# A change to a kernel

A Trainium2 kernel in Tile for eight cores. Each change is traced through the code before it is run; then its result is given, and at the end why.

## The inputs

From the reference program:

~~~python
D_MODEL = 1024
BATCH = 1
SEQ = 1024
DEPTH = 1
N_MIXERS = 4
GROUP_WIDTH = D_MODEL // N_MIXERS
N_HEADS = 4
HEAD_DIM = GROUP_WIDTH // N_HEADS
CHUNK = 64
CONV_WIDTH = 4
GLA_RANK = 16
GLA_TAU = 16.0
ROPE_BASE = 10000.0
N_GROUPS = 4
EXPERTS_PER_GROUP = 4
N_EXPERTS = N_GROUPS * EXPERTS_PER_GROUP
TOP_K = 2
D_EXPERT = D_MODEL // 2
ALPHA = (2 * DEPTH) ** 0.25
BETA = (8 * DEPTH) ** -0.25
LN_EPS = 1e-5
NORM_EPS = 1e-6
W = GROUP_WIDTH
IN_SPLITS = (W, W, W, W, W, W, W, W, N_HEADS, N_HEADS, W, W, W, W, GLA_RANK, W, W, W, W)
IN_DIM = 16 * W + 2 * N_HEADS + GLA_RANK
kernel_name = "hybrid_parallel_mixer_moe_block"
_first_inputs = setup_float32
_narrow_inputs = setup_float32
~~~

The reference program's inputs, by name, type and shape, before any split over the cores:

~~~text
x: bfloat16 [1, 1024, 1024]
c: bfloat16 [1, 1024]
ada_w: bfloat16 [1, 1024, 6144]
ada_b: bfloat16 [1, 6144]
w_in: bfloat16 [1, 1024, 4120]
mlstm_conv: bfloat16 [1, 4, 512]
mlstm_gate_b: bfloat16 [1, 8]
gla_w2: bfloat16 [1, 16, 256]
gla_b2: bfloat16 [1, 256]
hgrn_lb: bfloat16 [1, 256]
ret_norm: bfloat16 [1, 256]
mlstm_norm: bfloat16 [1, 256]
gla_norm: bfloat16 [1, 256]
hgrn_norm: bfloat16 [1, 256]
w_out: bfloat16 [1, 1024, 1024]
ln1_g: bfloat16 [1, 1024]
ln1_b: bfloat16 [1, 1024]
router_w: bfloat16 [1024, 16]
router_b: bfloat16 [16]
exp_w1: bfloat16 [1, 16, 1024, 512]
exp_w3: bfloat16 [1, 16, 1024, 512]
exp_w2: bfloat16 [1, 16, 512, 1024]
ln2_g: bfloat16 [1, 1024]
ln2_b: bfloat16 [1, 1024]
~~~

## The kernel

This version passes the check below. Parts that the changes do not touch are left out, as marked.

~~~python
import numpy as np
import ml_dtypes
import concourse.bass as bass
from concourse import mybir
from concourse.kernels.custom_comms.mesh import tile_mesh_allgather_device, tile_mesh_alltoall_device, tile_mesh_einops_device
BF = mybir.dt.bfloat16
F32 = mybir.dt.float32
U16 = mybir.dt.uint16
OP = mybir.AluOpType
AF = mybir.ActivationFunctionType
AX = mybir.AxisListType
G8 = [list(range(8))]
ALPHA = 2.0 ** 0.25
ALL = ("core_a", "core_b", "hbm")
HEAD = ("core_a", "core_b")
def input_shard_spec():
    return {
        "ada_w": (None, None, ALL),
        "ada_b": (None, ALL),
        "gla_w2": (None, None, HEAD),
        "gla_b2": (None, HEAD),
        "ret_norm": (None, HEAD),
        "mlstm_norm": (None, HEAD),
        "gla_norm": (None, HEAD),
        "hgrn_norm": (None, HEAD),
        "exp_w1": (None, None, None, ALL),
# ... lines 27 to 32 stand in the diff
    t["ident"] = np.eye(128, dtype=np.float32).astype(bf)
    j = np.arange(128)[:, None]
    i = np.arange(128)[None, :]
    m = ((j // 16 == i // 16) & (j <= i)).astype(np.uint16)
    t["maskb"] = np.tile(m, (1, 4))
    bo = np.zeros((128, 128), np.float32)
    bo[:64, :64] = 1 / 64
    bo[64:, 64:] = 1 / 64
    t["blk"] = bo.astype(bf)
    t["cenm"] = (np.eye(128) - bo).astype(bf)
    al = np.float32(ALPHA) * np.eye(128, dtype=np.float32)
    ahi = al.astype(bf)
    t["alid"] = np.stack([ahi, (al - ahi.astype(np.float32)).astype(bf)], 1)
    perm = np.zeros((128, 128), np.float32)
# ... lines 47 to 50 left out
    t["perm"] = perm.astype(bf)
# ... lines 52 to 54 left out
    t["dret"] = np.stack([np.where(ii >= jj, np.exp(g * np.maximum(ii - jj, 0)), 0) / 8 for g in lg]).astype(bf)
    t["cm"] = np.where(ii >= jj, 0.0, -1e30).astype(np.float32)
    tok = np.arange(4)[None, :] * 128 + np.arange(128)[:, None]
    t["wret"] = np.stack([np.exp(g * (511 - tok)) for g in lg]).astype(np.float32)
    qr = np.zeros((8, 64, 512), np.float32)
    for r in range(8):
        qr[r] = (np.exp(lg[r // 2] * np.arange(1, 513)) / 8)[None, :]
    t["qret"] = qr.astype(bf)
    inv = 10000.0 ** (-np.arange(0, 64, 2, dtype=np.float32) / 64)
    pos = np.arange(1024, dtype=np.float32)
    ang = (pos[:, None] * inv[None, :].astype(np.float32)).astype(np.float32)
    c = np.cos(ang).T
    s = np.sin(ang).T
    c4 = np.tile(c, (4, 1))
    s4 = np.tile(s, (4, 1))
    t["cs"] = np.stack([np.stack([c4[:, h * 512:(h + 1) * 512], s4[:, h * 512:(h + 1) * 512]], 1) for h in range(2)]).astype(bf)
    per = np.zeros((8, 128, 12), np.float32)
# ... lines 72 to 78 left out
    p = np.arange(128)
    for r in range(8):
        per[r, :, 5] = 64 * (8 * (p // 64) + r)
    per[:, :, 6] = p % 64
    per[:, :, 7] = 1.0
    for r in range(8):
        per[r, :, 8] = 128 * r + 64 * (p // 64)
    t["tri"] = (p[:, None] < p[None, :]).astype(np.float32).astype(bf)
# ... lines 87 to 92 stand in the diff
    i_ = 0
    for nb in (4, 2, 1):
        for c in range(nb):
            sel[(p % (8 // nb)) * nb + c, i_, p] = 1
            i_ += 1
    t["sel"] = sel.astype(bf)
    t["per"] = per
    pk = {}
    pk["ident"] = t.pop("ident")
# ... lines 102 to 108 stand in the diff
    return t
def kernel(tc, ins, outs):
    nc = tc.nc
    out = outs[0]
    pid = nc.partition_id()
    head = pid // 2
    half = pid % 2
    V, S, P, T = nc.vector, nc.scalar, nc.gpsimd, nc.tensor
    tb = {k: nc.inline_tensor(v, name="tb_" + k) for k, v in _tables().items()}
    def act(o, i, f, bias=None, scale=None):
        kw = {}
        if bias is not None:
            kw["bias"] = bias
        if scale is not None:
            kw["scale"] = scale
        return S.activation(o, i, f, **kw)
    def mm(o, l, r, start, stop, sk=False):
        return T.matmul(o, l, r, start=start, stop=stop, skip_group_check=sk)
    def after(a, b):
        tc.add_manual_dep(a.ins, b.ins.name, mybir.DependencyInfo(mybir.DependencyClass.NoSync, mybir.DependencyReason.DATA), reason="engine order")
    def tables(name, *prev):
        t = S.preload_act_table_set(name)
        for p_ in prev:
            after(t, p_)
# ... lines 133 to 135 left out
    with top:
        cst = top.enter_context(tc.sbuf_pool(name="cst", bufs=1))
        ps = top.enter_context(tc.psum_pool(name="ps", bufs=1))
        def pst(name, shape=(128, 512), dt=F32, tag="ps", bufs=4):
            return ps.tile(list(shape), dt, name=name, tag=tag, bufs=bufs)
        def load(name, shape, dt, src, eng=None, pool=None):
            x = (pool or cst).tile(list(shape), dt, name=name)
            (eng or nc.sync).dma_start(out=x[:], in_=src)
            return x
        ident = cst.tile([128, 128], BF, name="ident")
        modc = cst.tile([128, 48], F32, name="modc")
        WO = cst.tile([128, 8, 1024], BF, name="WO", tag="WO", bufs=1)
        W13 = cst.tile([128, 8, 16, 2, 64], BF, name="W13")
        RW = cst.tile([128, 8, 16], BF, name="RW")
        rbt = cst.tile([128, 16], BF, name="rbt")
        xres = cst.tile([128, 1024], BF, name="xres")
        yT = [cst.tile([128, 8, 64], BF, name="yT%d" % a) for a in range(2)]
        yR = [cst.tile([128, 8, 64], BF, name="yR%d" % a) for a in range(2)]
        with tc.sbuf_pool(name="mx", bufs=1) as mx:
            c8 = load("c8", (8, 128), BF, ins["c"][0].rearrange("(k p) -> k p", k=8), pool=mx)
            nc.sync.dma_start(out=ident[:], in_=tb["ident"][:, :])
            ada = mx.tile([128, 8, 768], BF, name="ada", tag="ada")
            for q in range(2):
                nc.sync.dma_start(out=ada[:, 4 * q:4 * q + 4, :], in_=ins["ada_w"][0, 512 * q:512 * q + 512, :].rearrange("(k p) c -> p k c", p=128))
            adb = load("adb", (6, 128), BF, ins["ada_b"][0].rearrange("(j p) -> j p", j=6), pool=mx)
            xs = mx.tile([128, 4, 1024], BF, name="xs", tag="xs")
            xv = ins["x"][0, bass.ds(half * 512, 512), :].rearrange("(n p) d -> p n d", p=128)
            nc.sync.dma_start(out=xs[:], in_=xv)
            xh = mx.tile([4, 1024], BF, name="xh")
            nc.sync.dma_start(out=xh[0:3, :], in_=ins["x"][0, bass.ds(half * 509, 3), :])
            fr = load("fr", (128, 16), F32, tb["fr"][bass.ds(pid, 1)].rearrange("o p f -> p (o f)"))
# ... lines 167 to 170 left out
            win = ins["w_in"][0].rearrange("(k p) c -> p k c", p=128)
            nc.gpsimd.dma_start(out=wl[:, :, 32:33], in_=win[:, :, bass.ds(head + 2048, 1)])
            nc.gpsimd.dma_start(out=wl[:, :, 64:65], in_=win[:, :, bass.ds(head + 2052, 1)])
            gw2 = load("gw2", (16, 64), BF, ins["gla_w2"][0], eng=nc.gpsimd, pool=mx)
            gbt = mx.tile([96, 1], BF, name="gbt")
            nc.gpsimd.dma_start(out=gbt[32:33, :], in_=ins["mlstm_gate_b"][0:1, bass.ds(head, 1)])
            nc.gpsimd.dma_start(out=gbt[64:65, :], in_=ins["mlstm_gate_b"][0:1, bass.ds(head + 4, 1)])
            colb = mx.tile([128, 4], BF, name="colb")
            nc.gpsimd.dma_start(out=colb[0:64, 0:1], in_=ins["gla_b2"][:, :].rearrange("o p -> p o"))
            for m_ in range(2):
                nc.gpsimd.dma_start(out=cwt[64 * m_:64 * m_ + 64, :],
                                    in_=ins["mlstm_conv"][0, :, bass.ds(head * 64 + 256 * m_, 64)].rearrange("k c -> c k"))
            OFF = [0, 256, 1024, 1280, 512, 1536, 768, 1792, 2056, 3096, 2312, 3352, 2568, 3608, 2824, 3864]
            wi = cst.tile([128, 8, 16, 64], BF, name="wi", tag="wiw2", bufs=1)
            nc.sync.dma_start(out=wl[:, :, 0:16], in_=win[:, :, 3080:3096])
            lnr = cst.tile([8, 4, 128], BF, name="lnr")
# ... lines 187 to 193 stand in the diff
                    nc.sync.dma_start(out=cb[:], in_=tb["cb"][:, :])
                    nc.sync.dma_start(out=rk[:], in_=tb["rk"][bass.ds(pid, 1)].rearrange("o p f -> p (o f)"))
            nc.sync.dma_start(out=fc[:], in_=tb["fc"][:, :])
            cs = rk[:, 0:1024].rearrange("p (a f) -> p a f", a=2)
            dret, qret = rk[:, 1024:1536], rk[0:64, 1536:2048]
            perm, blk, cenm, tri = (cb[:, 128 * i_:128 * i_ + 128] for i_ in range(4))
            alid = cb[:, 512:768].rearrange("p (a f) -> p a f", a=2)
            maskb = cb[:, 768:1280].bitcast(U16)
            cm, bavg, i11 = fc[:, 0:512], fc[:, 512:896].rearrange("p (a f) -> p a f", a=3), fc[:, 896:907]
            for a, n in enumerate(("ln1_g", "ln1_b", "ln2_g", "ln2_b")):
                nc.sync.dma_start(out=lnr[:, a, :], in_=ins[n][0].rearrange("(k c) -> k c", k=8))
            nc.sync.dma_start(out=colb[0:64, 1:2], in_=ins["ret_norm"][:, :].rearrange("o p -> p o"))
            nc.sync.dma_start(out=colb[64:128, 1:2], in_=ins["mlstm_norm"][:, :].rearrange("o p -> p o"))
            nc.sync.dma_start(out=colb[0:64, 2:3], in_=ins["gla_norm"][:, :].rearrange("o p -> p o"))
            nc.sync.dma_start(out=colb[64:128, 2:3], in_=ins["hgrn_norm"][:, :].rearrange("o p -> p o"))
            wov = ins["w_out"][0].rearrange("(m h d) c -> m d h c", m=4, h=4)
            for m_ in range(4):
                nc.sync.dma_start(out=WO[:].rearrange("p (h a) c -> p h a c", a=2)[64 * (m_ % 2):64 * (m_ % 2) + 64, :, m_ // 2, :], in_=wov[m_])
            nc.sync.dma_start(out=RW[:], in_=ins["router_w"][:, :].rearrange("(k p) e -> p k e", p=128))
            for k in range(8):
                for w_, n in enumerate(("exp_w1", "exp_w3")):
                    nc.sync.dma_start(out=W13[:, k, :, w_, :], in_=ins[n][0, :, 128 * k:128 * k + 128, :].rearrange("e p f -> p e f"))
            for s in range(2):
                nc.sync.dma_start(out=xres[64 * s:64 * s + 64, :], in_=ins["x"][0, bass.ds(pid * 64 + 512 * s, 64), :])
            islot = cst.tile([128, 1408], mybir.dt.int16, name="islot")
            nc.sync.dma_start(out=islot[:], in_=tb["islot"][:, :])
            nc.sync.dma_start(out=rbt[:], in_=ins["router_b"][:].partition_broadcast(128))
# ... lines 221 to 226 left out
            one1 = cst.tile([1, 128], BF, name="one1")
            V.memset(one1[:], 1.0)
            nones = cst.tile([1, 128], F32, name="nones")
            V.memset(nones[:], -1.0)
            onef = cst.tile([1, 1], F32, name="onef")
            V.memset(onef[:], 1.0)
            zrow = cst.tile([1, 512], BF, name="zrow")
            V.memset(zrow[:], 0.0)
            epsn = cst.tile([128, 1], F32, name="epsn")
            V.memset(epsn[:], 1e-6)
            epsl = cst.tile([128, 1], F32, name="epsl")
            V.memset(epsl[:], 1e-5)
# ... lines 239 to 241 left out
            ld6 = tables("natural_log_exp_and_others", act(th[:], c8[:], AF.Tanh, scale=0.5))
# ... lines 243 to 247 left out
            T.transpose(pc[:], cdb[:], ident[0:8, 0:8])
            condT = mx.tile([128, 8], BF, name="condT")
            V.tensor_copy(condT[:], pc[:])
            pm = pst("pm", (128, 6), F32, tag="acc", bufs=1)
            mm(pm[:], adb[:], ident[0:6, 0:6], True, False, True)
# ... lines 253 to 257 left out
            tile_mesh_allgather_device(tc, modc[:].rearrange("p (r j) -> p r j", r=8), mod6[:], "R p f -> S p R f", replica_groups=G8)
# ... lines 259 to 261 left out
            for k in range(8):
                pt = pst("pt", (128, 512), BF)
                for n in range(4):
                    T.transpose(pt[:, 128 * n:128 * n + 128], xs[:, n, 128 * k:128 * k + 128], ident[:])
                if k % 2:
                    V.tensor_copy(xT[:, k, :], pt[:])
                else:
                    act(xT[:, k, :], pt[:], AF.Copy)
            pth = pst("pth", (128, 8, 4), BF)
            for k in range(8):
                T.transpose(pth[:, k, 0:3], xh[0:3, 128 * k:128 * k + 128], ident[0:3, 0:3])
            hT = xT
            for k in range(8):
                if k % 3 == 2:
                    act(hT[:, k, :], xT[:, k, :], AF.Identity, bias=modc[:, k:k + 1], scale=sc1p[:, k:k + 1])
# ... lines 277 to 279 left out
            V.tensor_tensor(hh[:], pth[:, :, 0:3], sc1p[:].unsqueeze(2).to_broadcast([128, 8, 3]), OP.mult)
            V.tensor_tensor(hh[:], hh[:], modc[:, 0:8].unsqueeze(2).to_broadcast([128, 8, 3]), OP.add)
            hhb = mx.tile([128, 8, 3], BF, name="hhb")
            V.tensor_scalar(hhb[:], hh[:], per[:, 0:1], None, OP.mult)
            onesq = cst.tile([128, 128], F32, name="onesq")
            V.memset(onesq[:], 1.0)
            onesb = cst.tile([128, 128], BF, name="onesb")
# ... lines 287 to 297 left out
            for k in range(4):
                V.tensor_scalar(dgs[:, k, :], ident[:], cwf[:, k:k + 1], None, OP.mult)
# ... lines 300 to 310 left out
            act(irow[:], plr[32:33, :], AF.Identity, bias=gb[32:33, :])
            frow = mx.tile([1, 512], F32, name="frow")
            act(frow[:], plr[64:65, :], AF.Identity, bias=gb[64:65, :])
# ... lines 314 to 316 left out
            act(fe[:], fa[:], AF.Exp, scale=-1.0)
            fl = fa
            ln_a = act(fl[:], fe[:], AF.Ln, bias=onef[0:1, :])
            lfr = fa
            V.scalar_tensor_tensor(lfr[:], frow[:], 0.0, fl[:], OP.min, OP.subtract)
            Brow = frow
            V.tensor_tensor_scan(Brow[:], one1[0:1, 0:1].to_broadcast([1, 512]), lfr[:], 0.0, OP.mult, OP.add)
            arow = irow
            V.tensor_tensor(arow[:], irow[:], Brow[:], OP.subtract)
# ... lines 326 to 331 left out
            tile_mesh_allgather_device(tc, mrc[:], mex[:], "R p f -> S p R f", replica_groups=G8)
            minr = mx.tile([1, 1], F32, name="minr")
            minr_ = V.tensor_scalar(minr[:], mrc[0:1, bass.ds(head * 2, 1), 0:1].rearrange("p a b -> p (a b)"), per[0:1, 0:1], None, OP.mult)
# ... lines 335 to 338 left out
            lnf = cst.tile([8, 6, 128], BF, name="lnf")
            V.tensor_copy(lnf[:, 0:4, :], lnr[:])
            identf = cst.tile([128, 128], F32, name="identf")
            V.tensor_copy(identf[:], ident[:])
            pg2 = pst("pg2", (8, 2, 128), tag="pf", bufs=1)
            for a_ in range(2):
                T.transpose(pg2[:, a_, :], modc[:, (40, 16)[a_]:(48, 24)[a_]], identf[:])
            V.tensor_copy(lnf[:, 4:6, :], pg2[:])
            g1r = cst.tile([128, 1024], BF, name="g1r")
            for hf in range(2):
                pb = pst("pb", tag="pf", bufs=1)
# ... lines 350 to 355 stand in the diff
            act(Z[0:64, :], pz[:], AF.Identity, bias=cols[0:64, 0:1])
            pKB = proj("pKB", 10)
            act(Z[64:128, :], pKB[64:128, :], AF.Copy)
            kB = mx.tile([128, 512], F32, name="kB")
            V.tensor_copy(kB[0:64, :], pKB[0:64, :])
            za = mx.tile([128, 512], F32, name="za", tag="tB")
            act(za[:], Z[:], AF.Abs)
            act(za[:], za[:], AF.Exp, scale=-1.0)
            zl = za
            ln_b = act(zl[:], za[:], AF.Ln, bias=1.0)
            after(ln_a, ld6)
            after(ln_b, ld6)
            th_ = []
            lf = mx.tile([128, 512], F32, name="lf", tag="tC")
            V.scalar_tensor_tensor(lf[:], Z[:], 0.0, zl[:], OP.min, OP.subtract)
            ka = mx.tile([128, 512], F32, name="ka", tag="tmp", bufs=2)
            V.tensor_tensor(ka[64:128, :], lf[64:128, :], Z[64:128, :], OP.subtract)
# ... lines 373 to 378 left out
            V.tensor_tensor(E2[:].rearrange("p (c t) -> p c t", t=16), G3[:, :, 15:16].to_broadcast([128, 32, 16]), G3, OP.subtract)
            E1 = mx.tile([128, 512], F32, name="E1", tag="tA")
            V.tensor_tensor(E1[:].rearrange("p (c t) -> p c t", t=16), G3, G3[:, :, 7:8].to_broadcast([128, 32, 16]), OP.subtract)
# ... lines 382 to 388 left out
            V.tensor_tensor_scan(gcum[:], rmask[:, 1:2].to_broadcast([128, 32]), ge[:], 0.0, OP.mult, OP.add)
            V.tensor_tensor(gcum[:], gcum[:], ge[:], OP.subtract)
# ... lines 391 to 393 left out
            for nm, src, sc, bi in (("kt", E2, None, None), ("qp", E1, None, per[:, 1:2]), ("kp", E1, -1.0, None), ("qt", Gc, None, per[:, 1:2])):
                e_ = mx.tile([128, 512], F32, name="exqp", tag="tC") if nm == "qp" else src
                act(e_[:], src[:], AF.Exp, bias=bi, scale=sc)
# ... lines 397 to 401 left out
            act(qB[0:64, :], pQB[0:64, :], AF.Copy)
            tq = mx.tile([128, 512], F32, name="tq", tag="tmp", bufs=2)
            th_.append(act(tq[64:128, :], pQB[64:128, :], AF.Tanh, scale=0.5))
            after(th_[-1], ln_a)
            after(th_[-1], ln_b)
# ... lines 407 to 412 left out
            P.tensor_tensor(Qt[:], qB[:], ex["qt"][:], OP.mult)
            Qi = mx.tile([128, 512], BF, name="Qi")
            qi_ = P.tensor_tensor(Qi[:].rearrange("p (c t) -> p c t", t=16), Qt[:].rearrange("p (c t) -> p c t", t=16),
                            dcs[:].unsqueeze(2).to_broadcast([128, 32, 16]), OP.mult)
            after(qi_, minr_)
            pR = proj("pR", 0)
            rb_ = mx.tile([128, 512], BF, name="rb_", tag="Pm", bufs=2)
            act(rb_[:], pR[:], AF.Copy)
# ... lines 421 to 424 left out
            r2 = mx.tile([128, 512], BF, name="r2", tag="Pr", bufs=2)
            V.tensor_tensor(r2[:], prr[:], cs[:, 1, :], OP.mult)
            QA = mx.tile([128, 512], BF, name="QA")
            KA = mx.tile([128, 512], BF, name="KA")
            V.tensor_tensor(QA[0:64, :], r1[0:64, :], r2[0:64, :], OP.add)
            V.tensor_tensor(KA[0:64, :], r1[64:128, :], r2[64:128, :], OP.add)
# ... lines 431 to 436 left out
            act(xe[:, 3:515], pM[:], AF.Copy)
            Vt = mx.tile([128, 4, 4, 64], BF, name="Vt")
            for J in range(4):
# ... lines 440 to 443 left out
                act(Vt[:, J, :, :].rearrange("p (a b) f -> p a (b f)", a=2), pv[:], AF.Copy)
# ... lines 445 to 448 left out
            th_.append(act(tcv[:], pcv[:], AF.Tanh, scale=0.5))
            after(th_[-1], ln_a)
            after(th_[-1], ln_b)
            V.scalar_tensor_tensor(QA[64:128, :], tcv[0:64, :], 1.0, pcv[0:64, :], OP.add, OP.mult)
            V.scalar_tensor_tensor(KA[64:128, :], tcv[64:128, :], 1.0, pcv[64:128, :], OP.add, OP.mult)
            pGA = proj("pGA", 6, tag="acc", bufs=1)
            tga = mx.tile([128, 512], F32, name="tga", tag="tmp", bufs=2)
            th_.append(act(tga[:], pGA[:], AF.Tanh, scale=0.5))
            after(th_[-1], ln_a)
            after(th_[-1], ln_b)
# ... lines 459 to 461 left out
            pGB = proj("pGB", 14, tag="pf", bufs=1)
            tgb = mx.tile([128, 512], F32, name="tgb", tag="tmp", bufs=2)
            th_.append(act(tgb[:], pGB[:], AF.Tanh, scale=0.5))
            after(th_[-1], ln_a)
            after(th_[-1], ln_b)
            gB = mx.tile([128, 512], BF, name="gB")
            after(V.scalar_tensor_tensor(gB[0:64, :], tgb[0:64, :], 1.0, pGB[0:64, :], OP.add, OP.mult), minr_)
            V.tensor_scalar(gB[64:128, :], tgb[64:128, :], 0.5, 0.5, OP.mult, OP.add)
            W2 = cst.tile([128, 8, 1024], BF, name="W2", tag="wiw2", bufs=1)
            nc.sync.dma_start(out=W2[:], in_=ins["exp_w2"][0].rearrange("(a b) f d -> (b f) a d", b=2))
# ... lines 472 to 481 left out
            for q in range(2):
# ... lines 483 to 487 left out
                P.memset(PB[:], 0.0)
                after(V.copy_predicated(PB[:], mkv, pq[:]), minr_)
# ... lines 490 to 498 left out
            for J in range(4):
                bl = slice(128 * J, 128 * J + 128)
                pk = pst("pkB", (128, 128), BF)
                T.transpose(pk[:], Kt[:, bl], ident[:])
                Kw = mx.tile([128, 128], BF, name="KwB", bufs=2)
                act(Kw[:], pk[:], AF.Copy)
                pu = pst("pu", (128, 64, 8))
                for q in range(2):
                    vbd = VB[:, J, q]
                    vb_ = P.tensor_tensor(vbd, Vt[:, J, 2 + q, :].unsqueeze(2).to_broadcast([128, 64, 8]),
                                    vbm[:].unsqueeze(1).to_broadcast([128, 64, 8]), OP.mult)
                    mm(pu[64 * q:64 * q + 64, :, :], Kw[:, 64 * q:64 * q + 64], vbd, True, True, True)
                azb = mx.tile([128, 64, 8], F32, name="azb", tag="azb", bufs=1)
                act(azb[:], az[:, 8 * J:8 * J + 8].unsqueeze(1).to_broadcast([128, 64, 8]), AF.Copy)
# ... lines 513 to 516 left out
                if J == 0:
                    after(sc_, mr_)
                act(Sb[:, 8 * J + 1:8 * J + 9, :].rearrange("p c v -> p v c"), St[:], AF.Copy)
# ... lines 520 to 529 left out
            pMb = pst("pMb", tag="acc", bufs=1)
            pmb_ = mm(pMb[:], nones[:], Mrow[:], True, True)
            Mb = mx.tile([128, 512], F32, name="Mb")
            act(Mb[:], pMb[:], AF.Copy)
# ... lines 534 to 539 left out
            act(wj[:], acol[:], AF.Exp, bias=Mb[:, 511:512])
            pS = pst("pS", (128, 72))
            for J in range(4):
                pk = pst("pk", (128, 128), BF)
                T.transpose(pk[:], KA[:, 128 * J:128 * J + 128], ident[:])
                Kw = mx.tile([128, 128], BF, name="Kw", bufs=2)
                V.tensor_scalar(Kw[:, 0:64], pk[:, 0:64], wret[:, J:J + 1], None, OP.mult)
                V.tensor_scalar(Kw[:, 64:128], pk[:, 64:128], wj[:, J:J + 1], None, OP.mult)
# ... lines 548 to 553 left out
            tile_mesh_allgather_device(tc, srx[:], sx[:].rearrange("p a f -> p (a f)"), "R p f -> S p R f", replica_groups=G8)
            oA = pst("oA", tag="oA", bufs=1)
            dn = pst("dn", tag="acc", bufs=1)
            for J in range(4):
# ... lines 558 to 567 left out
                V.scalar_tensor_tensor(ag[:, 0:n], Mb[:, sl], acol[:, J:J + 1], cm[:, 0:n], OP.add, OP.min)
                ee = ag
                act(ee[:, 0:n], ag[:, 0:n], AF.Exp, bias=per[:, 3:4])
# ... lines 571 to 574 left out
            pmi = pst("pmi", (128, 1), tag="pf", bufs=1)
# ... lines 576 to 579 left out
            act(Wq[64:128, :], Mb[64:128, :], AF.Exp, bias=minb[64:128, :])
            qAi = mx.tile([128, 512], BF, name="qAi")
            P.tensor_tensor(qAi[64:128, :], QA[64:128, :], Wq[64:128, :], OP.mult)
            P.tensor_tensor(qAi[0:64, :], QA[0:64, :], qret[:], OP.mult)
            pmb = pst("pmb", tag="pf", bufs=1)
            t_ = mm(pmb[:], nones[:], mrow[:], True, True)
            after(t_, pmb_)
# ... lines 587 to 590 left out
            sin_ = V.tensor_scalar(sin[:].rearrange("p a f -> p (a f)"), srx[:, bass.ds(head * 2, 1), :].rearrange("p a f -> p (a f)"), per[:, 0:1], None, OP.mult)
            nrep = mx.tile([128, 64], BF, name="nrep")
            nr_ = V.tensor_copy(nrep[64:128, :], sin[64:128, 0, 64:65].to_broadcast([64, 64]))
            for kk in range(8):
                w_ = (P if kk < 6 else V).tensor_tensor(WO[:, kk, :], WO[:, kk, :], g1r[:], OP.mult)
                after(w_, vb_ if kk < 6 else nr_)
# ... lines 597 to 602 left out
            act(oBs[0:64, :], oB[0:64, :], AF.Copy)
# ... lines 604 to 609 left out
            after(act(dd[64:128, :], dd[64:128, :], AF.Ln), ld6)
            act(dd[64:128, :], dd[64:128, :], AF.Exp, scale=-1.0)
# ... lines 612 to 614 left out
            after(act(rsb[:], pvb[:], AF.Ln, bias=epsn[:]), ld6)
            act(rsb[:], rsb[:], AF.Exp, scale=-0.5)
# ... lines 617 to 627 left out
            V.tensor_tensor(yT[1][:].rearrange("p s t -> p (s t)"), tB[:], rsb[:], OP.mult)
            tile_mesh_alltoall_device(tc, yR[1][:], yT[1][:], replica_groups=G8)
            pvr = pst("pvr")
            mm(pvr[:], blk[:], sq[:], True, True)
            rs = mx.tile([128, 512], F32, name="rs", tag="tmp", bufs=2)
            after(act(rs[:], pvr[:], AF.Ln, bias=epsn[:]), ld6)
            act(rs[:], rs[:], AF.Exp, scale=-0.5)
            tA = mx.tile([128, 512], F32, name="tA", tag="tB")
# ... lines 636 to 641 stand in the diff
                hs_ = slice(512 * hf, 512 * hf + 512)
                for a_ in range(2):
                    mm(rr[hf][:], alid[:, a_, :], xres[:, hs_], a_ == 0, False)
# ... lines 645 to 650 stand in the diff
            hA = cst.tile([128, 8], F32, name="hA")
            hC = cst.tile([128, 8], F32, name="hC")
            s2p = cst.tile([128, 8], F32, name="s2p")
            c_ = V.tensor_scalar(s2p[:], modc[:, 32:40], 1.0, None, OP.add)
            after(c_, lasty)
            V.tensor_tensor(hA[:], plc[:, 0, :], s2p[:], OP.mult)
            V.tensor_tensor(hC[:], plc[:, 1, :], s2p[:], OP.mult)
            V.tensor_tensor(hC[:], hC[:], modc[:, 24:32], OP.add)
            hCb = cst.tile([128, 8], BF, name="hCb")
            V.tensor_copy(hCb[:], hC[:])
            RWf = cst.tile([128, 8, 16], F32, name="RWf")
            V.tensor_copy(RWf[:], RW[:])
            RWs = cst.tile([128, 8, 16], BF, name="RWs")
            V.tensor_tensor(RWs[:], RWf[:], hA[:].unsqueeze(2).to_broadcast([128, 8, 16]), OP.mult)
            prb = pst("prb", (1, 16), tag="pf", bufs=1)
            for k in range(8):
                mm(prb[:], hC[:, k:k + 1], RWf[:, k, :], k == 0, k == 7)
            rbias = cst.tile([1, 16], F32, name="rbias")
            V.tensor_copy(rbias[:], prb[:])
            st = tk.tile([128, 2, 6], F32, name="st")
            for hf in range(2):
                V.bn_stats(st[:, hf, :], rr[hf][:])
# ... lines 673 to 675 left out
            after(act(rs_[:], mv[:, 1:2], AF.Ln, bias=epsl[:]), ld6)
            act(rs_[:], rs_[:], AF.Exp, scale=-0.5)
            nmr = tk.tile([128, 1], F32, name="nmr")
            V.scalar_tensor_tensor(nmr[:], mv[:, 0:1], -1.0, rs_[:], OP.mult, OP.mult)
            xn = tk.tile([128, 1024], BF, name="xn")
            V.tensor_scalar(xn[:, 0:512], rr[0][:], mv[:, 0:1], rs_[:], OP.subtract, OP.mult)
            act(xn[:, 512:1024], rr[1][:], AF.Identity, bias=nmr[:], scale=rs_[:])
            hx = tk.tile([128, 8, 128], BF, name="hx")
            for q in range(2):
                px = pst("px", (128, 4, 128), BF)
                for k in range(4):
                    T.transpose(px[:, k, :], xn[:, 128 * (4 * q + k):128 * (4 * q + k) + 128], ident[:])
                o_ = hx[:, 4 * q:4 * q + 4, :]
                if q:
# ... lines 690 to 697 stand in the diff
            mm(plg[:], onesq[0:1, :], rbias[:], False, True)
            mxl = tk.tile([128, 1], F32, name="mxl")
            V.tensor_reduce(mxl[:], plg[:], AX.X, OP.max, negate=True)
            pe = tk.tile([128, 16], F32, name="pe")
            sm = tk.tile([128, 1], F32, name="sm")
            sil_ = tables("silu_and_others", S.activation(pe[:], plg[:], AF.Exp, bias=mxl[:], accum_out=sm[:]))
            V.reciprocal(sm[:], sm[:])
# ... lines 705 to 716 left out
            V.tensor_tensor(t1[:].unsqueeze(2), hi[:, :, 0:1], hi[:, :, 1:2], OP.max)
            V.tensor_tensor(u1[:].unsqueeze(2), hi[:, :, 0:1], hi[:, :, 1:2], OP.min)
            V.tensor_tensor(u2[:].unsqueeze(2), lo[:, :, 0:1], lo[:, :, 1:2], OP.max)
# ... lines 720 to 723 left out
            V.tensor_reduce(gm[:], gs[:], AX.X, OP.max)
# ... lines 725 to 729 left out
            V.tensor_tensor(ing[:], eq[:, 1:5], eq[:, 0:4], OP.subtract)
            wm = tk.tile([128, 4, 4], F32, name="wm")
            V.tensor_tensor(wm[:], sl_[:], u1[:].unsqueeze(2).to_broadcast([128, 4, 4]), OP.is_ge)
            V.tensor_tensor(wm[:], wm[:], ing[:].unsqueeze(2).to_broadcast([128, 4, 4]), OP.mult)
            V.tensor_tensor(wm[:], wm[:], pb_[:], OP.mult)
            ws = tk.tile([128, 1], F32, name="ws")
            V.tensor_reduce(ws[:], wm[:], AX.XY, OP.add)
# ... lines 737 to 742 left out
            tile_mesh_allgather_device(tc, gall[:], gt[:], "R p f -> S p R f", replica_groups=G8, stream="ag")
            NT = 11
# ... lines 745 to 747 left out
            for r in range(8):
                mm(pp[:, r + 1:9, :], onesb[:], fl[:, r:r + 1, :].to_broadcast([128, 8 - r, 4]), False, r == 7, True)
            I32 = mybir.dt.int32
            nti = tk.tile([128, 4], I32, name="nti")
# ... lines 752 to 757 left out
            V.tensor_tensor(base[:], ends[:], ntf[:], OP.subtract)
            V.tensor_scalar(base[:], base[:], 128.0, None, OP.mult)
            pos3 = tk.tile([128, 8, 4], F32, name="pos3")
            V.tensor_tensor(pos3[:], pp[:, 0:8, :], base[:].unsqueeze(1).to_broadcast([128, 8, 4]), OP.add)
            V.tensor_tensor(pos3[:], pos3[:], fl, OP.mult)
            pos = tk.tile([128, 8], F32, name="pos")
            V.tensor_reduce(pos[:], pos3[:], AX.X, OP.add)
            gi = tk.tile([128, NT], F32, name="gi")
            V.tensor_scalar(gi[:], i11[:], ends[:, 0:1], None, OP.is_ge)
            for g in (1, 2):
                V.scalar_tensor_tensor(gi[:], i11[:], ends[:, g:g + 1], gi[:], OP.is_ge, OP.add)
# ... lines 769 to 774 stand in the diff
                n = j1 - j0
                OH = tk.tile([128, 8, 640], BF, name="OH", bufs=2)
                for r in range(8):
                    V.tensor_scalar(OH[:, r, 0:128 * n], islot[:, 128 * j0:128 * j1], pos[:, r:r + 1], None, OP.is_equal)
                pgt = pst("pgt", (128, 5, 24))
                for j in range(j0, j1):
                    for r in range(8):
# ... lines 782 to 787 stand in the diff
                V.tensor_scalar(ot[:, 0:n, 1:2], gs_[:, 0:n, 22:23], -4096.0, 4096.0, OP.mult, OP.add)
                V.tensor_tensor(oi[:, 1, j0:j1].unsqueeze(2), ot[:, 0:n, 0:1], ot[:, 0:n, 1:2], OP.add)
                for j in range(j0, j1):
# ... lines 791 to 822 stand in the diff
                    T.transpose(pT[k // 4][:, k % 4, :], hg[:, j, 128 * k:128 * k + 128], ident[:])
                for k in range(8):
                    if k < 4:
# ... lines 826 to 834 stand in the diff
                b0, b1 = BAT[b]
                gv = T.value_load(gii[0:1, j:j + 1], min_val=0, max_val=3)
                ph = pst("ph", (128, 4, 2, 64))
                for k in range(8):
                    mm(ph[:], hs[:, k, :], W13[:, k, bass.ds(gv * 4, 4), :, :], k == 0, k == 7)
                si = tk.tile([128, 4, 64], F32, name="si", bufs=2)
                act(si[:], ph[:, :, 0, :], AF.Silu)
                V.tensor_tensor(si[:], si[:], g4[:, j, :].unsqueeze(2).to_broadcast([128, 4, 64]), OP.mult)
# ... lines 843 to 845 left out
            def down1(j):
                b, gv, aa = st_[j]
                pa = pst("pa", (128, 2, 128), BF, tag="pf", bufs=1)
                for q in range(2):
                    T.transpose(pa[:, q, :], aa[:, 2 * q:2 * q + 2, :].rearrange("p a b -> p (a b)"), ident[:])
                aT = tk.tile([128, 2, 128], BF, name="aT", bufs=2)
                act(aT[:], pa[:], AF.Copy)
                st_[j] = b, gv, aT
            def down2(j):
# ... lines 855 to 889 stand in the diff
                mm(pst2[:], bavg[:, (4, 2, 1).index(nb), :], mq[:], True, True)
                yield
                mn = tk.tile([128, 2], F32, name="mn", bufs=2)
# ... lines 893 to 923 stand in the diff
                for j in range(b0, b1):
                    sc = nc.gpsimd.indirect_dma_start(out=out[0], out_offset=bass.IndirectOffsetOnAxis(ap=oi[:, 1, j:j + 1].bitcast(mybir.dt.uint32), axis=0),
                                                 in_=oals[b][:, j - b0], in_offset=None, bounds_check=1023, oob_is_err=False)
                    for p_ in scs:
                        tc.declare_no_dep(sc.ins, p_.ins, reason="each token is in one slot: the rows differ")
                    scs.append(sc)
            def ordered(eng):
                last = []
                class Ordered:
                    def __getattr__(self, n):
                        f = getattr(eng, n)
                        def call(*a, **k):
                            r = f(*a, **k)
                            if hasattr(r, "ins"):
                                if last:
                                    after(r, last.pop())
# ... lines 940 to 942 left out
                return Ordered()
            V, S, T = ordered(V), ordered(S), ordered(T)
            gens = {}
            def step(b):
                if b not in gens:
                    gens[b] = norm2(b)
                return next(gens[b], gens) is not gens
# ... lines 950 to 959 stand in the diff
            tr(0)
            tr(1)
            up(0)
            for j in range(NT):
                if j + 2 < NT:
                    tr(j + 2)
                run(j, 0)
                down1(j)
                run(j, 1)
                if j + 1 < NT:
                    up(j + 1)
                else:
                    S.preload_act_table_set("natural_log_exp_and_others")
# ... lines 973 to 976 left out
~~~

## The check

Each version is built for the chip and then run in the instruction-level simulator with its race detector on. The run must end, and the outputs must be finite and agree with the reference within bounds. A version can fail by a data race, a semaphore race, a deadlock, NaN or inf, wrong values, a read of memory that it has not written, or a refusal by the build. The simulator fills memory that was never written with NaN and refuses most reads of bytes that still belong to an earlier tile. Tile gives a tile its slot at its first write; tiles of one tag take their slots in the order in which the code first writes them, while other ready work may be reordered; a deadlock over slots is found when the kernel is built.

## Change 1, to the kernel above

~~~diff
--- before.py
+++ after.py
@@ -27,6 +27,7 @@
         "exp_w3": (None, None, None, ALL),
         "exp_w2": (None, None, ALL, None),
     }
+BAT = [(0, 4), (4, 6), (6, 8), (8, 10), (10, 11)]
 def _tables():
     bf = ml_dtypes.bfloat16
     t = {}
@@ -87,6 +88,13 @@
     t["i11"] = np.tile(np.arange(11), (128, 1)).astype(np.float32)
     t["islot"] = np.tile(np.arange(1408), (128, 1)).astype(np.int16)
     t["bavg"] = np.stack([(p[:, None] // w == p[None, :] // w) / w for w in (2, 4, 8)], 1).astype(np.float32)
+    om = np.zeros((128, 5, 11), np.float32)
+    of = np.zeros((128, 5), np.float32)
+    for b, (b0, b1) in enumerate(BAT):
+        w = 8 // (b1 - b0)
+        om[p, b, b0 + p % 8 // w] = w
+        of[:, b] = p % w
+    t["own"] = np.concatenate([om.reshape(128, 55), of], 1)
     sel = np.zeros((8, 15, 128), np.float32)
     for c in range(8):
         sel[c, 7 + c] = 1
@@ -102,7 +110,7 @@
     pk["rk"] = np.concatenate([np.concatenate([t["cs"][r % 2].reshape(128, 1024), t["dret"][r // 2], np.pad(t["qret"][r], ((0, 64), (0, 0)))], 1)[None] for r in range(8)])
     pk["cb"] = np.concatenate([t["perm"], t["blk"], t["cenm"], t["tri"], t["alid"].reshape(128, 256), t["maskb"].view(bf)], 1)
     pk["fr"] = np.concatenate([t["per"], t["wret"][np.arange(8) // 2]], 2)
-    pk["fc"] = np.concatenate([t["cm"], t["bavg"].reshape(128, 384).astype(np.float32), t["i11"]], 1)
+    pk["fc"] = np.concatenate([t["cm"], t["bavg"].reshape(128, 384).astype(np.float32), t["i11"], t["own"]], 1)
     pk["sel"] = t["sel"]
     pk["islot"] = t["islot"]
     t = pk
@@ -187,7 +195,7 @@
             sel = load("sel", (8, 15, 128), BF, tb["sel"][:, :, :])
             rk = mx.tile([128, 2048], BF, name="rk")
             cb = cst.tile([128, 1280], BF, name="cb")
-            fc = cst.tile([128, 907], F32, name="fc")
+            fc = cst.tile([128, 967], F32, name="fc")
             for sl in (10, 11, 8, 9, 0, 1, 2, 3, 4, 5, 12, 13, 6, 7, 14, 15):
                 nc.sync.dma_start(out=wi[:, :, sl, :], in_=win[:, :, bass.ds(head * 64 + OFF[sl], 64)])
                 if sl == 9:
@@ -350,6 +358,12 @@
                 for q in range(4):
                     mm(pb[:, 128 * q:128 * q + 128], sel[:, 7 + 4 * hf + q, :], lnf[:, 5, :], True, True, True)
                 act(g1r[:, 512 * hf:512 * hf + 512], pb[:], AF.Copy)
+            g2r = cst.tile([128, 1024], BF, name="g2r")
+            for hf in range(2):
+                pb = pst("pb", tag="pf", bufs=1)
+                for q in range(4):
+                    mm(pb[:, 128 * q:128 * q + 128], sel[:, 7 + 4 * hf + q, :], lnf[:, 4, :], True, True, True)
+                act(g2r[:, 512 * hf:512 * hf + 512], pb[:], AF.Copy)
             pz = pst("pz", (64, 512))
             mm(pz[:], gw2[:], lrb[:], True, True)
             Z = mx.tile([128, 512], F32, name="Z", tag="tA")
@@ -636,6 +650,9 @@
             V.tensor_tensor(tA[:], pmn[:], gAc[:], OP.mult)
             lasty = V.tensor_tensor(yT[0][:].rearrange("p s t -> p (s t)"), tA[:], rs[:], OP.mult)
             tile_mesh_alltoall_device(tc, yR[0][:], yT[0][:], replica_groups=G8)
+            for q in range(4):
+                w_ = P.tensor_tensor(W2[:, 2 * q:2 * q + 2, 512:1024], W2[:, 2 * q:2 * q + 2, 512:1024], g2r[:, 512:1024].unsqueeze(1).to_broadcast([128, 2, 512]), OP.mult)
+                after(w_, lasty)
         with tc.sbuf_pool(name="tk", bufs=1, reuse_waits="tile") as tk:
             rr = [pst("po0"), pst("po1")]
             for hf in range(2):
@@ -645,6 +662,9 @@
             for hf, kk in [(hf, 2 * h_ + a_) for a_ in (1, 0) for hf in range(2) for h_ in range(4)]:
                     h_, a_ = kk // 2, kk % 2
                     lastw = mm(rr[hf][:], yR[a_][:, 2 * h_:2 * h_ + 2, :], WO[:, kk, 512 * hf:512 * hf + 512], False, kk == 6)
+            ln1r = tk.tile([128, 2, 1024], BF, name="ln1r")
+            for a, n in enumerate(("ln1_g", "ln1_b")):
+                nc.sync.dma_start(out=ln1r[:, a, :], in_=ins[n][0].partition_broadcast(128))
             plc = pst("plc", (128, 2, 8), BF, tag="pf", bufs=1)
             for a in range(2):
                 T.transpose(plc[:, a, :], lnr[:, a, :], ident[0:8, 0:8])
@@ -690,8 +710,12 @@
                     act(o_, px[:], AF.Copy)
                 else:
                     V.tensor_copy(o_, px[:])
+            x1 = tk.tile([128, 1024], BF, name="x1")
             xg = nc.dram_tensor("xg", [1024, 1024], BF, kind="Internal")
             tile_mesh_allgather_device(tc, xg[:, :], xn[:], "R p f -> S (R p) f", replica_groups=G8)
+            P.tensor_tensor(x1[:], xn[:], ln1r[:, 0, :], OP.mult)
+            P.tensor_tensor(x1[:], x1[:], ln1r[:, 1, :], OP.add)
+            x1g = nc.dram_tensor("x1g", [1024, 1024], BF, kind="Internal")
             plg = pst("plg", (128, 16))
             for k in range(8):
                 mm(plg[:], hx[:, k, :], RWs[:, k, :], k == 0, False)
@@ -769,6 +793,7 @@
             gii = tk.tile([128, NT], I32, name="gii")
             V.tensor_copy(gii[:], gi[:])
             oi = tk.tile([128, 2, NT], I32, name="oi")
+            ip = tk.tile([128, NT, 2], BF, name="ip")
             g4 = tk.tile([128, NT, 4], F32, name="g4")
             hg = tk.tile([128, NT, 1024], BF, name="hg")
             for j0, j1 in ((0, 2), (2, 6), (6, 11)):
@@ -782,6 +807,7 @@
                         mm(pgt[:, j - j0, :], OH[:, r, 128 * (j - j0):128 * (j - j0) + 128], gall[:, r, :], r == 0, r == 7, True)
                 gs_ = tk.tile([128, 5, 24], F32, name="gs_", bufs=2)
                 V.tensor_copy(gs_[:, 0:n, :], pgt[:, 0:n, :])
+                V.tensor_copy(ip[:, j0:j1, :], gs_[:, 0:n, 21:24:2])
                 V.tensor_tensor(oi[:, 0, j0:j1].unsqueeze(2), gs_[:, 0:n, 23:24], gs_[:, 0:n, 21:22], OP.add)
                 ot = tk.tile([128, 5, 2], F32, name="ot", bufs=2)
                 V.tensor_tensor(ot[:, 0:n, 0:1], gs_[:, 0:n, 20:21], gs_[:, 0:n, 21:22], OP.add)
@@ -791,32 +817,42 @@
                     P.indirect_dma_start(out=hg[:, j, :], out_offset=None, in_=xg[:, :],
                                          in_offset=bass.IndirectOffsetOnAxis(ap=oi[:, 0, j:j + 1].bitcast(mybir.dt.uint32), axis=0))
                 V.tensor_reduce(g4[:, j0:j1, :], gs_[:, 0:n, 0:16].rearrange("p j (g e) -> p j e g", g=4), AX.X, OP.add)
+            tile_mesh_allgather_device(tc, x1g[:, :], x1[:], "R p f -> S (R p) f", replica_groups=G8)
+            po_ = pst("po_", (128, NT, 2))
+            own_ = ident[:, bass.ds(pid * 16, 16)].unsqueeze(2).to_broadcast([128, 16, 8])
+            mm(po_[:], own_, ip[:], True, True)
+            ow = tk.tile([128, NT], F32, name="ow")
+            V.tensor_reduce(ow[:], po_[:], AX.X, OP.add)
+            ow5 = tk.tile([128, 5, NT], F32, name="ow5")
+            V.tensor_tensor(ow5[:], fc[:, 907:962].rearrange("p (b j) -> p b j", b=5), ow[:].unsqueeze(1).to_broadcast([128, 5, NT]), OP.mult)
+            owr = tk.tile([128, 5], F32, name="owr")
+            V.tensor_reduce(owr[:], ow5[:], AX.X, OP.add)
+            oix = tk.tile([128, 5], I32, name="oix")
+            V.tensor_tensor(oix[:], owr[:], fc[:, 962:967], OP.add)
+            xrs = {}
+            for b, (b0, b1) in enumerate(BAT):
+                nb = b1 - b0
+                xrs[b] = tk.tile([128, nb, 128], BF, name="xr2", tag="xr%d" % b)
+                P.indirect_dma_start(out=xrs[b][:].rearrange("p c n -> p (c n)"), out_offset=None, in_=x1g[:, :].rearrange("t (f c) -> (t f) c", c=nb * 128),
+                                     in_offset=bass.IndirectOffsetOnAxis(ap=oix[:, b:b + 1].bitcast(mybir.dt.uint32), axis=0))
             LT = {}
             si_ = 0
             for nb in (4, 2, 1):
-                LT[nb] = cst.tile([128, 5, nb, 128], BF, name="LT%d" % nb)
+                LT[nb] = cst.tile([128, 2, nb, 128], BF, name="LT%d" % nb)
                 for c in range(nb):
-                    pln = pst("pln", (128, 4, 128), tag="pf", bufs=1)
-                    after(mm(pln[:], sel[:, si_ + c, :], lnf[:, 0:4, :], True, True), lastw)
-                    after(act(LT[nb][:, 0:2, c, :], pln[:, 0:2, :], AF.Copy, scale=ALPHA), sil_)
-                    act(LT[nb][:, 2:4, c, :], pln[:, 2:4, :], AF.Copy)
-                pg = pst("pg", (128, 4, 128), tag="pf", bufs=1)
-                for c in range(nb):
-                    mm(pg[:, c, :], sel[:, si_, :], lnf[:, 4, :], True, True, True)
+                    pln = pst("pln", (128, 2, 128), tag="pf", bufs=1)
+                    after(mm(pln[:], sel[:, si_, :], lnf[:, 2:4, :], True, True), lastw)
+                    after(act(LT[nb][:, :, c, :], pln[:], AF.Copy), sil_)
                     si_ += 1
-                act(LT[nb][:, 4], pg[:, 0:nb, :], AF.Copy)
-            BAT = [(0, 4), (4, 8), (8, 10), (10, 11)]
             scs = []
-            ysbs, xrs, zs, obs, oals = {}, {}, {}, {}, {}
-            OWN = {b: None for b in range(4)}
+            ysbs, zs, obs, oals = {}, {}, {}, {}
             st_ = {}
             def tr(j):
                 b = [i for i, (b0, b1) in enumerate(BAT) if b0 <= j < b1][0]
                 b0, b1 = BAT[b]
                 nb = b1 - b0
                 if j == b0:
-                    ysbs[b] = tk.tile([128, nb, 1024], BF, name="ysb", tag="ysb%d" % nb, bufs=2 if nb == 4 else 1)
-                    OWN[b] = tk.tile([128, nb, 16, nb, 8 // nb], BF, name="own", tag="own%d" % nb, bufs=2 if nb == 4 else 1)
+                    ysbs[b] = tk.tile([128, nb, 1024], BF, name="ysb", tag="ysb%d" % nb, bufs=1 if nb == 4 else 2)
                 hs = tk.tile([128, 8, 128], BF, name="hs", bufs=3)
                 pT = [pst("pT%d" % q, (128, 4, 128), BF) for q in range(2)]
                 for k in range(8):
@@ -826,9 +862,6 @@
                         V.tensor_scalar(hs[:, k, :], pT[0][:, k, :], hA[:, k:k + 1], hC[:, k:k + 1], OP.mult, OP.add)
                     else:
                         act(hs[:, k, :], pT[1][:, k - 4, :], AF.Identity, bias=hC[:, k:k + 1], scale=hA[:, k:k + 1])
-                for q, cp in ((0, V.tensor_copy), (1, S.copy)):
-                    n_ = 4 // nb
-                    cp(OWN[b][:, :, :, j - b0, n_ * q:n_ * q + n_].rearrange("p c q k -> p k c q"), pT[q][:, :, bass.ds(pid * 16, 16)].rearrange("p (k c) q -> p k c q", c=nb))
                 st_[j] = (b, hs)
             def up(j):
                 b, hs = st_[j]
@@ -855,35 +888,28 @@
                 b, gv, aT = st_[j]
                 b0, b1 = BAT[b]
                 nb = b1 - b0
-                ysb, own = ysbs[b], OWN[b]
+                ysb = ysbs[b]
                 py = [pst("py0", tag="oA", bufs=1), pst("py1", tag="oB", bufs=1)]
                 for hf in range(2):
                     for q in range(2):
                         mm(py[hf][:], aT[:, q, :], W2[:, bass.ds(gv * 2 + q, 1), 512 * hf:512 * hf + 512], q == 0, q == 1)
-                V.tensor_copy(ysb[:, j - b0, 0:512], py[0][:])
+                V.tensor_tensor(ysb[:, j - b0, 0:512], py[0][:], g2r[:, 0:512], OP.mult)
                 act(ysb[:, j - b0, 512:1024], py[1][:], AF.Copy)
-                if j == b1 - 1:
-                    pxo = pst("pxo", (128, nb, 128), BF, tag="acc", bufs=1)
-                    for c in range(nb):
-                        T.transpose(pxo[:, c, :], own[:, c].rearrange("p q t k -> p (q t k)"), ident[:])
-                    xr2 = xrs[b] = tk.tile([128, nb, 128], F32, name="xr2", tag="xr%d" % nb, bufs=2 if nb == 4 else 1)
-                    V.tensor_tensor(xr2[:], pxo[:], LT[nb][:, 0], OP.mult)
-                    V.tensor_tensor(xr2[:], xr2[:], LT[nb][:, 1], OP.add)
             def reduce_(b):
                 nb = BAT[b][1] - BAT[b][0]
-                zs[b] = tk.tile([128, nb, 128], BF, name="z", tag="z%d" % nb, bufs=2 if nb == 4 else 1)
+                zs[b] = tk.tile([128, nb, 128], BF, name="z", tag="z%d" % nb, bufs=1 if nb == 4 else 2)
                 tile_mesh_einops_device(tc, zs[b][:].rearrange("p c n -> p (c n)"), ysbs[b][:].rearrange("p t d -> p (t d)").rearrange("p (f m) -> p f m", f=8), reduce="R (S p) f m -> S (p f) m", op=OP.add, sizes={"S": 8, "p": 16, "f": 8}, replica_groups=G8, stream=b % 2)
             def norm2(b):
                 nb = BAT[b][1] - BAT[b][0]
                 z, xr2, lt = zs[b], xrs[b], LT[nb]
                 fl_ = lambda a: a.rearrange("p a b -> p (a b)")
-                r2 = tk.tile([128, nb, 128], F32, name="r2", tag="r2%d" % nb, bufs=2 if nb == 4 else 1)
-                V.tensor_tensor(r2[:], z[:], lt[:, 4], OP.mult)
-                V.tensor_tensor(r2[:], r2[:], xr2[:], OP.add)
+                r2 = tk.tile([128, nb, 128], F32, name="r2", tag="r2%d" % nb, bufs=1 if nb == 4 else 2)
+                V.scalar_tensor_tensor(fl_(r2[:]), fl_(xr2[:]), ALPHA, fl_(z[:]), OP.mult, OP.add)
                 s6 = tk.tile([128, 6], F32, name="s6", bufs=2)
                 V.bn_stats(s6[:], fl_(r2[:]))
                 mq = tk.tile([128, 2], F32, name="mq", bufs=2)
                 V.bn_aggr(mq[:], s6[:])
+                V.tensor_scalar(mq[:, 1:2], mq[:, 1:2], 1e-5, None, OP.add)
                 V.scalar_tensor_tensor(mq[:, 1:2], mq[:, 0:1], mq[:, 0:1], mq[:, 1:2], OP.mult, OP.add)
                 yield
                 pst2 = pst("pst2", (128, 2), tag="acc", bufs=1)
@@ -893,31 +919,30 @@
                 V.tensor_copy(mn[:], pst2[:])
                 vr = tk.tile([128, 1], F32, name="vr", bufs=2)
                 V.scalar_tensor_tensor(vr[:], mn[:, 0:1], mn[:, 0:1], mn[:, 1:2], OP.mult, OP.subtract)
-                V.tensor_scalar(vr[:], vr[:], -1.0, 0.0, OP.mult, OP.max)
-                if b == 0:
+                V.tensor_scalar(vr[:], vr[:], -1.0, 1e-5, OP.mult, OP.max)
+                if b < 2:
                     y = tk.tile([128, 1], F32, name="rq_y")
                     t = tk.tile([128, 1], F32, name="rq_t")
                     i32 = mybir.dt.int32
-                    V.tensor_scalar(vr[:], vr[:], 1e-5, None, OP.add)
                     V.tensor_scalar(y[:].bitcast(i32), vr[:].bitcast(i32), 1, None, OP.logical_shift_right)
                     V.tensor_scalar(y[:].bitcast(i32), y[:].bitcast(i32), -1, 0x5f3759df, OP.mult, OP.add)
-                    for _ in range(3):
+                    for _ in range(2):
                         yield
                         V.scalar_tensor_tensor(t[:], vr[:], y[:], y[:], OP.mult, OP.mult)
                         V.tensor_scalar(t[:], t[:], -0.5, 1.5, OP.mult, OP.add)
                         V.tensor_tensor(y[:], y[:], t[:], OP.mult)
                     vr = y
                 else:
-                    act(vr[:], vr[:], AF.Ln, bias=epsl[:])
+                    act(vr[:], vr[:], AF.Ln)
                     act(vr[:], vr[:], AF.Exp, scale=-0.5)
                 yield
-                ob = obs[b] = tk.tile([128, nb, 128], BF, name="ob", tag="ob%d" % nb, bufs=2 if nb == 4 else 1)
-                V.scalar_tensor_tensor(fl_(r2[:]), fl_(r2[:]), mn[:, 0:1], fl_(lt[:, 2]), OP.subtract, OP.mult)
-                V.scalar_tensor_tensor(fl_(ob[:]), fl_(r2[:]), vr[:], fl_(lt[:, 3]), OP.mult, OP.add)
+                ob = obs[b] = tk.tile([128, nb, 128], BF, name="ob", tag="ob%d" % nb, bufs=1 if nb == 4 else 2)
+                V.scalar_tensor_tensor(fl_(r2[:]), fl_(r2[:]), mn[:, 0:1], fl_(lt[:, 0]), OP.subtract, OP.mult)
+                V.scalar_tensor_tensor(fl_(ob[:]), fl_(r2[:]), vr[:], fl_(lt[:, 1]), OP.mult, OP.add)
             OA = cst.tile([128, 8, 1024], BF, name="OA", tag="WO", bufs=1)
             def gather_(b):
                 nb = BAT[b][1] - BAT[b][0]
-                oals[b] = OA[:, 4 * b:4 * b + 4, :] if nb == 4 else tk.tile([128, nb, 1024], BF, name="oal", tag="oal%d" % nb, bufs=1)[:]
+                oals[b] = OA[:, 0:4, :] if b == 0 else OA[:, 2 * b + 2:2 * b + 4, :] if b < 3 else tk.tile([128, nb, 1024], BF, name="oal", tag="oal%d" % nb, bufs=1)[:]
                 tile_mesh_allgather_device(tc, oals[b].rearrange("p t d -> p (t d)").rearrange("p (f m) -> p f m", f=8), obs[b][:].rearrange("p c n -> p (c n)"), "R (q f) m -> S (R q) f m", sizes={"q": 16, "f": 8}, replica_groups=G8, stream="ag")
             def scatter_(b):
                 b0, b1 = BAT[b]
@@ -950,10 +975,11 @@
             def norm(b):
                 while step(b):
                     pass
-            hooks = {(3, 4): [(reduce_, 0)], (6, 0): [(step, 0)], (6, 2): [(step, 0)], (6, 3): [(step, 0)], (6, 4): [(step, 0)],
-                     (7, 0): [(step, 0)], (7, 2): [(step, 0)], (7, 3): [(norm, 0), (gather_, 0)], (7, 4): [(reduce_, 1), (scatter_, 0)],
-                     (9, 4): [(reduce_, 2)],
-                     (10, 4): [(norm, 1), (gather_, 1), (reduce_, 3), (norm, 2), (gather_, 2), (scatter_, 1), (norm, 3), (gather_, 3), (scatter_, 2), (scatter_, 3)]}
+            hooks = {(3, 4): [(reduce_, 0)], (5, 4): [(reduce_, 1)], (6, 2): [(step, 0)], (7, 0): [(step, 0)], (7, 2): [(step, 0)], (7, 3): [(step, 0)],
+                     (7, 4): [(norm, 0), (gather_, 0), (reduce_, 2), (scatter_, 0)],
+                     (8, 2): [(step, 1)], (9, 0): [(step, 1)], (9, 2): [(step, 1)], (9, 3): [(step, 1)], (9, 4): [(norm, 1), (gather_, 1), (reduce_, 3), (scatter_, 1)],
+                     (10, 2): [(step, 2)],
+                     (10, 4): [(reduce_, 4), (norm, 2), (gather_, 2), (scatter_, 2), (norm, 3), (gather_, 3), (norm, 4), (gather_, 4), (scatter_, 3), (scatter_, 4)]}
             def run(j, w):
                 for f_, b in hooks.get((j, w), ()):
                     f_(b)
~~~

### Trace

1. Hunks in order.
   - `BAT` becomes a global of five batches, (0,4),(4,6),(6,8),(8,10),(10,11).
   - `_tables` gains `own` (55 + 5 columns), packed into `fc`, which grows from 907 to 967 columns.
   - `g2r` [128,1024] is built through PSUM tag `pf`. Pool scales columns 512:1024 of `W2` by it, and the down projection scales columns 0:512.
   - `ln1r` is loaded, `x1` computed on Pool and gathered into DRAM `x1g`.
   - `ip`, `po_`, `ow`, `ow5`, `owr` and `oix` produce row indices; five indirect gathers fill `xrs[b]`.
   - `LT` shrinks to two rows; `OWN` and `pxo` go.
   - `norm2`, the buffer counts, `oals` and `hooks` change.

2. Table shapes. 512 + 384 + 11 = 907, and 55 + 5 = 60 more makes 967, which equals `fc`'s tile. `fc[:, 907:962]` is `om`, `fc[:, 962:967]` is `of`. `b0 + p % 8 // w` parses as b0 + ((p%8)//w). Batch 0: w=2, p=7 gives j=3. Batch 1: w=4, p=7 gives 4+1=5. Batch 4: w=8 gives 10. All lie inside 11 columns.

3. Does the index match the layout of `z`? `reduce="R (S p) f m -> S (p f) m"` with p=16, f=8 puts slot pid*16+m//8 and chunk f=m%8 on partition m. A chunk is nb*128 wide, so its token column is f//w and its piece of the row f%w, with w=8/nb. `om` selects b0+(p%8)//w with weight w and `of` adds p%w, giving row*w + f%w. `x1g[:, :].rearrange("t (f c) -> (t f) c", c=nb * 128)` has exactly w pieces per token. The largest index is 1023*w+w-1, inside the view. They agree.

4. Is the row number right? `ip` copies `gs_[:, 0:n, 21:24:2]`, columns 21 and 23, the pair that `oi[:, 0]` adds for `xg`. They come from `per` columns 6 and 8: p%64, and 128r+64(p//64), at most 960. Both are exact in bf16. Rows of `x1g` are (R p), the same as `xg`. An empty slot gives 0, a legal row, and its scatter index of at least 4096 is dropped by `bounds_check=1023`.

5. `po_`. `own_` is `ident` columns pid*16..+15, each repeated 8 times, so M=128 and column m picks partition pid*16+m//8. The moving operand is [128,11,2], 22 columns, in one bank with `True, True`. Both operands are bf16 in SBUF from partition 0. A stationary operand with two free dims already occurs (`yR[a_][:, 2 * h_:2 * h_ + 2, :]`), and a register offset on TensorE occurs in `W13[:, k, bass.ds(gv * 4, 4), :, :]`. Whether `pid` has a register on TensorE is decided in `nc.partition_id()`, not in printed lines; nothing printed limits it to some engines. `ip` is written for 0:2, 2:6, 6:11 before this matmul, so all 11 columns are defined.

6. Vector operands. `tensor_reduce` of `po_` over X gives [128,11] in fp32; the next products are fp32 from SBUF; `oix` is an fp32 sum converted to int32, as `oi` is. `ysb` takes one PSUM input, `py[0]`, and one SBUF input, `g2r`. The Trainium skill's PSUM page allows VectorE only one tensor input from PSUM, so this is legal.

7. Is Pool given PSUM anywhere? `W2`, `g2r`, `xn`, `ln1r` and `x1` are all SBUF, so no.

8. Gate arithmetic. `lnf[:, 4, :]` comes from `modc` 40:48, the row the old `LT[nb][:, 4]` used; `sel[:, 7 + 4 * hf + q, :]` repeats block 4hf+q on all partitions. The q loop scales a = 0..7 of `W2` once each, columns 512:1024 only, and `ysb` 0:512 is scaled on evacuation. Each half gets the gate once, and the reduce is a sum, so scaling before it is equivalent. `norm2` no longer multiplies by it.

9. Could TensorE read `W2` before Pool's write? `W2` is one tile; its DMA, the Pool writes and the later matmuls are ordered by Tile's dependencies. It is not read before `down2`.

10. Residual. x1 = `xn`*ln1_g + ln1_b, and `norm2` forms `xr2*ALPHA + z`, where the old code scaled both LN rows by ALPHA. `x1` is now bf16 with two roundings, and half of `W2` is rounded once more. That is bf16-sized noise ahead of a normalization whose output `ob` is bf16.

11. LN rows. `pln` is two rows, ln2_g and ln2_b, taken through `sel[:, si_, :]` with `si_` rising per c: 0..3, 4..5, 6. That is how `sel` was filled. `lt[:, 0]` multiplies and `lt[:, 1]` adds, matching.

12. Variance. 1e-5 goes into the per-partition variance; `bavg` averages, so `mn[:,1]` = E[x²]+eps; mean² minus that, negated, is var+eps. `AF.Ln` without bias then has a positive argument, as max is 1e-5. Two Newton steps from the seed leave roughly 5e-6 relative error.

13. Generators. With b<2 there are five yields. Batch 0: steps at (6,2),(7,0),(7,2),(7,3), then `norm` at (7,4). Batch 1: (8,2),(9,0),(9,2),(9,3), `norm` at (9,4). `rq_y` and `rq_t` with one buffer are therefore free for batch 1. Batch 2's step at (10,2) ends at the first yield, with no activation, so its Ln comes after the preload at j=10. The lines of `run` for w=2..4 are left out; the old hooks used the same places.

14. Slots. Tag `ysb2` has two buffers for batches 1, 2, 3. Batch 3 first writes at j=8; batch 1's reader is `reduce_(1)` at (5,4). `z2` for batch 3 comes with `reduce_(3)` at (9,4), after `norm` 1 in the same list. `r22` and `ob2` for batch 3 follow `norm` 1 and `gather_(1)`. `ysb1`, `z1` and `xr0..4` are used once each. No wait points backwards.

15. Reduces come after their last column: (3,4), (5,4), (7,4), (9,4), (10,4) for last j 3, 5, 7, 9, 10. `OA` slices 0:4, 4:6, 6:8 are disjoint; batches 3 and 4 use `oal2` and `oal1`. Can Pool block on a scatter before its gather? Each list has `gather_` first on every core. The internals of the mesh calls are not printed.

16. Does `xr2`'s gather read `x1g` early? The `x1g` gather is written before the indirect DMAs, and the view is of the same tensor, so Tile orders them as it does `xg`. `x1` needs `ln1r` and both halves of `xn`, all written above it. With `OWN` gone, no reader of it remains, and `pT` loses two readers along with their waits.

17. Space. `cst` gains 2 KiB and 240 B and loses 5.25 KiB of `LT`. `tk` gains 6 KiB for `ln1r` and `x1`, and loses about 2.75 from `own`, 2.75 from `xr` and 2 from `ysb`. Small growth at most.

18. Weighing. No fault was followed to an end. The riskiest new access is the indirect read of `x1g` through `oix`; step 3's agreement of `om`/`of` with the `(p f)` layout closes it, and the all-gather written before it supplies the data. What remains is the `pid` offset on a stationary operand and unseen mesh internals. The forecast is that the version passes.

Verdict before the run: it passes the check (chance of passing: 78 in 100).

### Result

The version was refused by the build.

~~~text
AssertionError: matmul: the stationary operand (lhsT) lowers to [[128, 128], [1, 16], [0, 8]], which must be a [K, M] pattern with exactly one free dimension (got 3 dims including the partition dim); slice or rearrange lhsT so its free dims merge (the compiler back end: "RHS AP can only have one free dimension")
~~~

## Trying a fix

The build refuses a matmul whose stationary operand lowers to `[[128, 128], [1, 16], [0, 8]]`. That is `own_`, added by the change: 16 columns of `ident` at step 1, each repeated 8 times at step 0, over 128 partitions. The step 0 and the step 1 cannot merge into one free dimension, so `mm(po_[:], own_, ip[:], True, True)` has 3 dims where `[K, M]` is required. Step 5 of the trace took `yR[a_][:, 2 * h_:2 * h_ + 2, :]` as a precedent, but its 2 rows of 64 are adjacent and merge into 128 columns. A repair can supply the same repeated columns stored densely. One Vector copy into a `[128, 16, 8]` tile does so; its two free dims then merge. The other stationary operands of the change, the slices of `sel`, already have one free dimension.

~~~diff
--- before.py
+++ after.py
@@ -820,6 +820,7 @@
             tile_mesh_allgather_device(tc, x1g[:, :], x1[:], "R p f -> S (R p) f", replica_groups=G8)
             po_ = pst("po_", (128, NT, 2))
-            own_ = ident[:, bass.ds(pid * 16, 16)].unsqueeze(2).to_broadcast([128, 16, 8])
-            mm(po_[:], own_, ip[:], True, True)
+            own_ = tk.tile([128, 16, 8], BF, name="own_")
+            V.tensor_copy(own_[:], ident[:, bass.ds(pid * 16, 16)].unsqueeze(2).to_broadcast([128, 16, 8]))
+            mm(po_[:], own_[:].rearrange("p a b -> p (a b)"), ip[:], True, True)
             ow = tk.tile([128, NT], F32, name="ow")
             V.tensor_reduce(ow[:], po_[:], AX.X, OP.add)
~~~

The stationary operand becomes 128 adjacent bf16 columns, so the refusal should go, with the same selection values as before. The register offset `pid * 16` moves to VectorE, where the earlier version already read `pT` with it. The new tile costs 256 bytes per partition and waits for nothing but `ident`. The refusal came before scheduling and simulation, so SBUF space, the second all-gather and the indirect reads of `x1g` are still untested; these carry most of the remaining risk. Chance of passing: 70 in 100.

The patched version passed the check.

The run confirms that the dense tile removes the refusal and that the whole version passes; the patched version was not run on a chip. The patch cures the fault for the check, keeps the whole change and adds one Vector copy and 256 bytes. "waits for nothing but `ident`" overlooks that `tk` is opened with `reuse_waits="tile"` after `mx` closes, so the tile may also wait for released bytes. No other place needs mending.

## Why change 1 failed

Two free dims of more than one element each merge into one only if the outer step equals the inner step times the inner count. For the broadcast that product is 0 * 8 = 0 against an outer step of 1. That lhsT must have one free dimension comes from the message. Before the change no printed matmul took a broadcast as its stationary operand: `own[:, c]` was a stored tile, flattened by `.rearrange("p q t k -> p (q t k)")` before its transpose.

On a chip. The build refuses this version, so no program exists and nothing reaches a chip.

The trace in hindsight. Step 5 went wrong. It saw the shape, "each repeated 8 times, so M=128", and accepted a second free dim on the strength of a slice whose steps and counts it did not write out. In `down1`, `aa[:, 2 * q:2 * q + 2, :]` is merged in the code itself, by `.rearrange("p a b -> p (a b)")`. Writing steps and counts for both operands of step 5 would have shown that `own_`, with its step 0, is the one that cannot merge. The `W13[:, k, bass.ds(gv * 4, 4), :, :]` of the same step was cited only for the register offset on TensorE, which it does show; as a moving operand it says nothing of how many free dims lhsT may have. Step 18 then named the register offset as the leftover doubt about this operand. The message does not name the offset; the patched version reads with it on VectorE, so its pass does not test that offset on a stationary operand.

Step 17 gives the `LT` saving as 5.25 KiB. The tiles shrink from 5 rows to 2 of nb * 256 bytes, nb summing to 7, so 3 * 7 * 256 = 5376 bytes: correct.

To carry over. When a change hands a broadcast or multi-dim view to a matmul as lhsT, write its [step, count] list: two dims of more than one element each do not merge unless outer step equals inner step times inner count; a sliced tile that merges is no precedent for a step-0 repeat.
